# A change to a kernel

A Trainium2 kernel in raw Bass. Each change is traced through the code before it is run; then its result is given, and at the end why.

## The inputs

From the reference program:

~~~python
D_MODEL = 1024
BATCH = 1
SEQ = 512
DEPTH = 4
DEC_BATCH = 8
DEC_SEQ = 1
PAST_LEN = 4096
PAGE_SIZE = 128
N_MIXERS = 3
N_SCONV_LAYERS = (DEPTH + 2) // 3
N_RWKV_LAYERS = (DEPTH + 1) // 3
N_GLA_LAYERS = DEPTH // 3
CONV_W = 3
RMS_EPS = 1e-6
N_MOD = 6
RWKV_HEAD = 64
RWKV_HEADS = D_MODEL // RWKV_HEAD
RWKV_DECAY_LORA = 64
RWKV_A_LORA = 64
RWKV_GATE_LORA = 128
RWKV_GN_EPS = 64e-5
GLA_HEADS = 4
GLA_DK_TOTAL = D_MODEL // 2
GLA_DV_TOTAL = D_MODEL
GLA_DK = GLA_DK_TOTAL // GLA_HEADS
GLA_DV = GLA_DV_TOTAL // GLA_HEADS
GLA_GATE_RANK = 16
GLA_GATE_NORMALIZER = 16.0
GLA_CHUNK = 64
D_FF = ((8 * D_MODEL // 3 + 127) // 128) * 128
kernel_name = 'hybrid_sconv_rwkv7_gla_convffn_adaln_step'
~~~

The reference program's inputs, by name, type and shape:

~~~text
x_prompt: float32 [1, 512, 1024]
x_sample: float32 [8, 1, 1024]
state_conv_a: float32 [2, 8, 2, 1024]
state_shift_b: float32 [1, 8, 1024]
state_wkv_b: float32 [1, 8, 16, 64, 64]
state_gla_c: float32 [1, 8, 4, 128, 256]
state_conv_ffn: float32 [4, 8, 2, 2816]
c_prompt: float32 [1, 1024]
c_sample: float32 [8, 1024]
ada_w: float32 [4, 1024, 6144]
ada_b: float32 [4, 6144]
norm_g: float32 [4, 4, 1024]
sconv_w_in: float32 [2, 1024, 3072]
sconv_conv_w: float32 [2, 3, 1024]
sconv_w_out: float32 [2, 1024, 1024]
rwkv_mu: float32 [1, 6, 1024]
rwkv_w_rkv: float32 [1, 3, 1024, 1024]
rwkv_w0: float32 [1, 1024]
rwkv_w1: float32 [1, 1024, 64]
rwkv_w2: float32 [1, 64, 1024]
rwkv_a0: float32 [1, 1024]
rwkv_a1: float32 [1, 1024, 64]
rwkv_a2: float32 [1, 64, 1024]
rwkv_g1: float32 [1, 1024, 128]
rwkv_g2: float32 [1, 128, 1024]
rwkv_k_k: float32 [1, 1024]
rwkv_k_a: float32 [1, 1024]
rwkv_r_k: float32 [1, 16, 64]
rwkv_lnx_w: float32 [1, 1024]
rwkv_lnx_b: float32 [1, 1024]
rwkv_w_o: float32 [1, 1024, 1024]
gla_w_in: float32 [1, 1024, 3072]
gla_wa1: float32 [1, 1024, 16]
gla_wa2: float32 [1, 16, 512]
gla_ba: float32 [1, 512]
gla_onorm_g: float32 [1, 256]
gla_w_o: float32 [1, 1024, 1024]
ffn_w_up: float32 [4, 1024, 5632]
ffn_conv_w: float32 [4, 3, 2816]
ffn_conv_b: float32 [4, 2816]
ffn_w_down: float32 [4, 2816, 1024]
~~~

## The kernel

This version passes the check below. Parts that the changes do not touch are left out, as marked.

~~~python
import math
from contextlib import ExitStack
import concourse.bass as bass
from concourse import mybir
F32 = mybir.dt.float32
F32R = mybir.dt.float32r
ALU = mybir.AluOpType
ACT = mybir.ActivationFunctionType
AX = mybir.AxisListType
P = 128
D = 1024
TP = 512
NS = 8
T = TP + NS
HALF = T // 2
KT = D // P
DFF = 2816
FT = DFF // P
NSEQ = 1 + NS
MODT = 6 * KT
GT = 3 * KT
# ... lines 22 to 30 left out
GH = 4
# ... lines 32 to 39 left out
SPAN = 3 * TG
# ... lines 41 to 46 stand in the diff
ADA_G = GT // KT
# ... lines 48 to 54 left out
def trunk_kernel(nc, A, O, depth):
    ctx = ExitStack()
    with ctx:
        cursor = [(nc.sbuf_base + 63) // 64 * 64]
        def at(name, shape, dt, offset):
            return nc.alloc_sbuf_tensor_at(name, shape, dt, offset=offset)
# ... lines 61 to 69 left out
        u_hi = sb("u_hi", [P, KT, T], F32R)
        u_lo = sb("u_lo", [P, KT, T], F32R)
        proj = at("proj", [P, KT, T], F32, u_off)
        big_off = cursor[0]
# ... lines 74 to 76 left out
        w_raw = sb("w_raw", [P, 2, KT, P])
        w_hi_at = cursor[0]
        w_hi = sb("w_hi", [P, 2, KT, P], F32R)
        w_lo = sb("w_lo", [P, 2, KT, P], F32R)
        ada_raw = sb("ada_raw", [P, 2, ADA_W])
        vecs = sb("vecs", [P, 7 * P])
        mod_m = sb("mod_m", [P, GT, NSEQ])
        mod_f = sb("mod_f", [P, GT, NSEQ])
# ... lines 85 to 89 left out
        eps_col = sb("eps_col", [P, 1])
# ... lines 91 to 110 left out
        warm = sb("warm", [P, 1])
# ... lines 112 to 201 left out
        t_ga = at("t_ga", [8, 2, T], F32, half_off)
# ... lines 203 to 214 stand in the diff
        g_so = prod[:, 0, 0:GDV]
# ... lines 216 to 224 left out
        banks = ctx.enter_context(nc.psum_tensor("banks", [P, 8 * 512], F32))
        bank = [banks[:, i * 512:(i + 1) * 512] for i in range(8)]
        tile_ps = [(bank[0], bank[1]), (bank[2], bank[3])]
# ... lines 228 to 230 left out
        rstd_ps = (bank[5][:, 0:TP], bank[7][:, P:P + NS])
        def sem(name):
            return ctx.enter_context(nc.semaphore(name))
# ... lines 234 to 239 left out
        w_loaded = [sem(f"w_loaded{i}") for i in range(2)]
        hi_done = sem("hi_done")
        lo_done = sem("lo_done")
        block_done = sem("block_done")
        tile_free = [sem(f"tile_free{i}") for i in range(2)]
# ... lines 245 to 251 stand in the diff
        st_loaded = [sem(f"st_loaded{i}") for i in range(2)]
# ... lines 253 to 255 left out
        gate_ready = sem("gate_ready")
# ... lines 257 to 267 left out
        norm_done = sem("norm_done")
        rstd_ready, rstd_turned = sem("rstd_ready"), sem("rstd_turned")
# ... lines 270 to 276 stand in the diff
        y_right = sem("y_right")
        y_sample_out = sem("y_sample_out")
        outs_done = sem("outs_done")
        dve_step = sem("dve_step")
# ... lines 281 to 321 left out
        wkv_copied, wkv_out_done = sem("wkv_copied"), sem("wkv_out_done")
# ... lines 323 to 325 left out
        rk_ready, bonus_mm, g_mm, gated, yhi_done, xy_ready = (sem("rk_ready"), sem("bonus_mm"), sem("g_mm"),
                                                               sem("gated"), sem("yhi_done"), sem("xy_ready"))
# ... lines 328 to 370 left out
        post = 0
        pre = 0
# ... lines 373 to 399 left out
        NBLK, NUNIT = count["blk"], count["unit"]
# ... lines 401 to 412 left out
            return 2 <= h < HALVES
# ... lines 414 to 422 stand in the diff
# ... lines 423 to 428 left out
        def _(sp):
# ... lines 430 to 437 left out
            def ada_columns(h, i):
                src = A["ada_w"][h // 2].rearrange("(k p) c -> p k c", p=P)
                c0 = (h % 2) * GT * P + i // KT * ADA_W
                return src[:, i % KT, c0:c0 + ADA_W]
# ... lines 442 to 450 left out
            def load_ahead(h, i, first=0):
                sp.dma_start(ahead_of(h)[i][:, :], ada_columns(h, first + i)).then_inc(ada_pro_loaded[i], 16)
            def load_again(h):
                for i in range(6):
# ... lines 455 to 465 stand in the diff
            w = A["ada_w"][0].rearrange("(k p) c -> p k c", p=P)
            for i in range(PRO_STEPS):
                sp.dma_start(ada_pro[i % len(ada_pro)][:, :, :], w[:, :, i * PRO_T * P:(i + 1) * PRO_T * P])\
                  .then_inc(ada_pro_loaded[i], 16)
            sp.wait_ge(st_zeroed, 1)
            for p in plan:
                l, n0, q0, a0 = p["l"], p["blk"], p["unit"], p["ada"]
                j = l // 3
                if p["kind"] == "sconv":
                    w = A["sconv_w_in"][j].rearrange("(k p) c -> p k c", p=P)
                    st = A["state_conv_a"][j].rearrange("b r c -> (b r) c")
                    for it in range(p["iters"]):
                        for e in range(2):
                            m = 2 * it + e
                            q_par = e
                            load_state(q0 + m, st[:, ds(m * P, P)])
# ... lines 482 to 487 stand in the diff
# ... lines 488 to 534 left out
                elif p["kind"] == "rwkv":
# ... lines 536 to 540 left out
                    for hh in range(2):
                        sp.dma_start(O["wkv_b_prompt"][0, 0].rearrange("(j a) v k -> a v j k", a=2)[hh],
                                     wkv_out[hh * HD:(hh + 1) * HD, :, :]).then_inc(wkv_out_done, 16)
                elif p["kind"] == "out":
                    w = {0: A["sconv_w_out"][j], 1: A["rwkv_w_o"][j % 1], 2: A["gla_w_o"][j % 1]}[l % 3]
                    w = w.rearrange("(k p) c -> p k c", p=P)
# ... lines 547 to 559 stand in the diff
# ... lines 560 to 624 left out
        def _(pool):
# ... lines 626 to 671 left out
            def low(n, s):
# ... lines 673 to 678 stand in the diff
                    ins = pool.tensor_tensor(w_lo[:, s, k:k + 2, :], w_raw[:, s, k:k + 2, :],
                                             w_hi[:, s, k:k + 2, :].bitcast(F32), ALU.subtract)
                ins.then_inc(lo_done, 1)
            def tails(q, e, ready):
                pool.wait_ge(ready, q + 1)
                pool.wait_ge(tail_turned, q + 1)
                pool.tensor_tensor(tail[:, e, 0:2], gate[:, e, TP:TP + 2], ones[:, 0:2], ALU.mult).then_inc(pool_step, 1)
                pool.tensor_tensor(tail[:, e, 2:2 + NS], gate[:, e, TP + 4:GW:3], ones[:, 0:NS], ALU.mult).then_inc(tail_copied, 1)
            low_parts(0, 0)
# ... lines 688 to 694 stand in the diff
                        n, k = n0 + 6 * it + 3 * e, 3 * e
                        low(n + 2, k % 2)
# ... lines 697 to 703 left out
                    conv_tile(p["iters"] - 1, 0, True)
                    conv_tile(p["iters"] - 1, 1, False)
# ... lines 706 to 772 left out
                elif p["kind"] == "rwkv":
# ... lines 774 to 811 left out
# ... lines 812 to 820 stand in the diff
                elif p["kind"] == "out":
                    with pool.Fori(0, p["iters"]) as it:
                        for e in range(2):
                            low(n0 + 2 * it + e + 1, (e + 1) % 2)
                elif p["kind"] == "up":
                    def hidden_tile(it, e, ahead):
                        tails(q0 + 2 * it + e, e, gate_ready)
# ... lines 828 to 834 stand in the diff
                    hidden_tile(p["iters"] - 1, 1, False)
# ... lines 836 to 845 left out
        def _(act):
# ... lines 847 to 859 left out
            def high(n, s):
                act.wait_ge(w_loaded[s], 16 * half_of(n) + 16)
                act.wait_ge(block_done, n + 1)
                act.activation(w_hi[:, s, :, :], w_raw[:, s, :, :], ACT.Copy).then_inc(hi_done, 1)
# ... lines 864 to 875 left out
# ... lines 876 to 884 stand in the diff
                    if in_norms(half) and k == 1:
                        copy_sums(ADA_G * (half - 1))
                act.wait_ge(sq_used, KT * (i + 1))
                root()
# ... lines 889 to 895 left out
            def copy_sums(group):
                late = 0 if group >= ADA_G else KT
# ... lines 898 to 906 stand in the diff
                if pair is not None and pair % (KT // 2) == KT // 2 - 1:
                    copy_sums((p["ada"] - GT) // KT + pair // (KT // 2))
            def square_last(s, n, index):
                act.wait_ge(sum_ready, index + 1)
# ... lines 911 to 917 left out
            for p in plan:
                l, n0, q0, t0 = p["l"], p["blk"], p["unit"], p["tile"]
                last = p["last"]
# ... lines 921 to 927 stand in the diff
                                act.wait_ge(scaled, s + 1)
                                act.activation(dw_hi[:, s, :, :], w_raw[:, s, :, :], ACT.Copy).then_inc(hi_done, 1)
# ... lines 930 to 979 left out
                        conv_tile(it, 1, it < p["iters"] - 1)
                elif p["kind"] == "rproj":
# ... lines 982 to 1035 left out
                    def key_factor(k):
                        if k >= 2:
                            act.wait_ge(keys_ready, k - 1)
                        else:
                            act.wait_ge(sig_a, k + 1)
                        act.activation(p_f[k % 2][:, :], rw_b[:, k, :], ACT.Identity,
                                       bias=one_less_ka[:, k:k + 1], scale=vec("rwkv_k_a", k)).then_inc(knorm_done, 1)
                    def prepare(b):
# ... lines 1044 to 1059 left out
                        elif b == 5:
# ... lines 1061 to 1069 stand in the diff
                        nb = n0 + 4 + KT * i
# ... lines 1071 to 1196 left out
                elif p["kind"] == "rwkv":
# ... lines 1198 to 1308 left out
                        act.activation(gn_tmp[:, k % 2, :], rw_y[:, k, :], ACT.Square).then_inc(csq_done, 1)
# ... lines 1310 to 1321 stand in the diff
                        for e in range(2):
                            n = n0 + 2 * it + e
                            nonlocal half_of
                            half_of = lambda _n, e=e: n0 // 2 + it + (e + 1) // 2
                            high(n + 1, (e + 1) % 2)
                            if final and e:
# ... lines 1328 to 1341 stand in the diff
                        act.wait_ge(tail_copied, q + 1)
                        place_state(q, e)
                        act.wait_ge(block_done, n + 3)
                        act.activation(gate[:, e, 2:2 + HALF], tile_ps[0][0][:, 0:HALF], ACT.Copy)
                        act.activation(gate[:, e, 2 + HALF:2 + TP], tile_ps[0][1][:, 0:TP - HALF], ACT.Copy)
                        act.activation(gate[:, e, TP + 4:GW:3], tile_ps[0][1][:, TP - HALF:HALF], ACT.Copy)\
                           .then_inc(gate_ready, 1)
# ... lines 1349 to 1355 stand in the diff
                        if ahead:
                            high(n + 3, 1)
# ... lines 1358 to 1364 stand in the diff
                    hidden_tile(p["iters"] - 1, 1, False)
# ... lines 1366 to 1398 left out
        def _(pe):
# ... lines 1400 to 1417 left out
                pe.sem_inc(s, 2)
# ... lines 1419 to 1426 stand in the diff
            def ada_columns(raw, k):
                parts = raw.rearrange("p (i g c) -> p g i c", i=2, g=NG)
                for g in range(NG):
                    mm = pe.matmul(acc_ps[g * QUAD:(g + 1) * QUAD, 0:2 * P], cT[:, k, :], parts[:, g, :, :],
                                   start=(k == 0), stop=(k == KT - 1))
                mm.then_inc(ada_used, 1)
# ... lines 1433 to 1435 left out
            def ada_slot(p, slot):
# ... lines 1437 to 1443 left out
                for s in range(2):
                    ada_raw_load(h, pair, s)
# ... lines 1446 to 1465 stand in the diff
                    between()
                pe.wait_ge(lo_done, n + 3)
                for k in range(nk):
                    for half in range(2):
                        mm = pe.matmul(tile_ps[slot][half][0:width, 0:HALF], w_lo[:, s, k, 0:width],
                                       xh[:, k0 + k, half * HALF:(half + 1) * HALF], start=False, stop=stop and k == nk - 1)
                return mm.then_inc(block_done, 1)
# ... lines 1473 to 1492 left out
            def turn_state(q, qh, e):
                pe.wait_ge(st_loaded[e], 16 * qh + 16)
                pe.wait_ge(st_placed, q + 1)
                pe.transpose(st_ps[:, 0:P], st_in[:, e, :], ident[:, :]).then_inc(st_turned, 1)
            def turn_tail(q, e):
                pe.wait_ge(tail_copied, q + 3)
                pe.wait_ge(rows_copied, q + 1)
                pe.transpose(tail_ps[0:2 + NS, 0:P], tail[:, e, :], ident[:, :]).then_inc(tail_turned, 1)
# ... lines 1501 to 1523 left out
            def statistics(i, half=0):
                for k in range(KT):
                    pe.wait_ge(sq_done, KT * i + k + 1)
                    token_sums(sq[:, k % 2, :], k == 0, k == KT - 1).then_inc(sq_used, 1)
                    if in_norms(half):
                        if k == 2:
                            turn_sums(ADA_G * (half - 1), 0)
                        elif 3 <= k < 7:
                            ada_ahead(half, KT + k - 3)
            def spread_rstd(norm):
                pe.wait_ge(rstd_ready, norm + 1)
                row = lambda g: ident[:, g * QUAD:g * QUAD + 1].to_broadcast([P, P])
# ... lines 1536 to 1542 stand in the diff
# ... lines 1543 to 1564 left out
            for p in plan:
# ... lines 1566 to 1608 left out
                elif p["kind"] == "rproj":
# ... lines 1610 to 1643 left out
                    def key_rows(k):
                        pe.wait_ge(kk_ready, max(k, 1))
                        if k < 2:
                            pe.wait_ge(sig_w, KT)
                            pe.wait_ge(sig_a, KT)
                        left, right = prep_banks(k)
                        for g in range(NG):
                            out = left[:, g * TG:(g + 1) * TG] if g < NG - 1 else right[:, 0:TG]
                            for hh in range(2):
                                c = g * QUAD + 2 * k + hh
                                mm = pe.matmul(out[hh * HD:(hh + 1) * HD, :], ident[:, c:c + 1].to_broadcast([P, HD]),
                                               p_rstd[:, :], start=True, stop=True)
                        mm.then_inc(ksum_done, 1)
                    def prepare(x):
# ... lines 1658 to 1660 left out
                        elif x == 1:
# ... lines 1662 to 1670 stand in the diff
                        for it in range(KT // 2):
                            for e in range(2):
                                pe.wait_ge(tile_free[e], tb // 2 + it + 1)
# ... lines 1674 to 2100 left out
                elif p["kind"] == "out":
# ... lines 2102 to 2120 left out
                                sample_products(b)
# ... lines 2122 to 2135 stand in the diff
                                out_block(it, e)
                elif p["kind"] == "up":
                    pe.wait_ge(std_done, p["norm"])
                    def hidden_tile(it, e, first=False):
                        q = q0 + 2 * it + e
                        turn_state(q, q0 // 2 + it, e)
                        if first:
# ... lines 2143 to 2155 stand in the diff
                elif p["kind"] == "down":
                    if l + 1 < depth:
                        pe.wait_ge(mod_ready, ada_group(p))
                    def down_pair(it):
                        for e in range(2):
                            pe.wait_ge(tile_free[e], t0 // 2 + it + 1)
                            for i, (k0, nk) in enumerate(DOWN_K):
# ... lines 2163 to 2165 left out
                                if l + 1 < depth and k % 2:
                                    ada_slot(p, 3 * it + k // 2)
                                    if 3 * it + k // 2 == GT // 2 - KT:
# ... lines 2169 to 2181 stand in the diff
                for t in range(4):
# ... lines 2183 to 2187 left out
        def _(dve):
            step = [0]
            base = [0]
            def link(ins):
                step[0] += 1
                ins.then_inc(dve_step, 1)
                dve.wait_ge(dve_step, base[0] + step[0])
# ... lines 2195 to 2212 left out
            def modulation(l, half, mod):
# ... lines 2214 to 2230 left out
                dve.wait_ge(mod_ready, g + 1)
            def inverse_root(norm):
# ... lines 2233 to 2239 stand in the diff
                    inverse_root(0)
                dve.wait_ge(pro_mod_mm, i + 1)
                if i >= 2:
                    dve.wait_ge(mod_mm, (i - 1) * NG)
# ... lines 2244 to 2258 left out
            def first_gate():
                dve.wait_ge(mod_mm, 2 * GT)
                c0 = col["ada_b"] + 2 * KT
                bias = vecs[:, c0:c0 + KT].unsqueeze(2).to_broadcast([P, KT, NSEQ])
                c0 = col["norm_g"] + KT
                gain = vecs[:, c0:c0 + KT].unsqueeze(2).to_broadcast([P, KT, NSEQ])
# ... lines 2265 to 2272 stand in the diff
                link(dve.tensor_scalar(conv[:, e, 0:CWD], gate[:, e, 0:CWD], w[0], None, ALU.mult))
# ... lines 2274 to 2284 left out
            def split_hidden(e, m):
# ... lines 2286 to 2288 left out
                dve.tensor_tensor(lo, prod[:, e, :], hi.bitcast(F32), ALU.subtract).then_inc(hid_ready, 1)
# ... lines 2290 to 2296 stand in the diff
                l, n0, q0, a0, t0 = p["l"], p["blk"], p["unit"], p["ada"], p["tile"]
                if p["kind"] == "pre":
# ... lines 2299 to 2302 left out
                    def normalise(k):
                        if KT * i + k >= 2:
                            dve.wait_ge(usb_done, KT * i + k - 1)
                        times_rstd(normed[:, k % 2, :], h[:, k, :]).then_inc(norm_done, 1)
# ... lines 2307 to 2314 stand in the diff
                        dve.tensor_copy(rw_u[:, :, TP:T], s8[:, 0])
# ... lines 2316 to 2331 left out
                elif p["kind"] == "post":
                    mod, proj_x = p["mod"], p["proj"]
                    for e in range(2):
                        dve.wait_ge(tile_free[e], t0 // 2 + 1)
                    link(dve.tensor_tensor(s8[:, 0], proj_x[:, :, TP:T], mod[:, 2 * KT:3 * KT, 1:NSEQ], ALU.mult))
                    inverse_root(p["norm"])
                    rs = spread(p["norm"])
# ... lines 2339 to 2353 stand in the diff
                    with dve.Fori(0, p["iters"]) as it:
# ... lines 2355 to 2538 left out
                elif p["kind"] == "rwkv":
# ... lines 2540 to 2708 left out
                    def gate_tile(k, behind):
                        dve.wait_ge(dve_step, base[0] + step[0] - behind)
                        dve.wait_ge(g_mm, k + 1)
                        if k >= 2:
                            dve.wait_ge(xy_ready, k - 1)
                        dve.tensor_tensor(gated_sb[:, k % 2, 0:TP], rw_y[:, k, 0:TP], bank[6 + k % 2][:, :], ALU.mult)\
                           .then_inc(gated, 1)
# ... lines 2716 to 2723 left out
# ... lines 2724 to 2735 stand in the diff
                    b, s, PER = base[0], step[0], 2 * 3
# ... lines 2737 to 2748 left out
                elif p["kind"] in ("out", "down"):
# ... lines 2750 to 2771 left out
                    else:
                        with dve.Fori(0, p["iters"] - 1) as it:
                            loop_steps(4, it)
                            for e in range(2):
# ... lines 2776 to 2785 stand in the diff
# ... lines 2786 to 2814 left out
~~~

## The check

Each version is built for the chip and then run in the instruction-level simulator with its race detector on. The run must end, and the outputs must be finite and agree with the reference within bounds. A version can fail by a data race, a semaphore race, a deadlock, NaN or inf, wrong values, a read of memory that it has not written, or a refusal by the build. The simulator fills memory that was never written with NaN and refuses most reads of bytes that still belong to an earlier tile.

## Change 1, to the kernel above

~~~diff
--- before.py
+++ after.py
@@ -41,6 +41,8 @@
 NW = TP // NG
 NGW = NW + NS
 PRO_T = 4
+H_POOL = (0, 2, 4)
+H_DVE = (1, 3, 5, 6, 7)
 PRO_STEPS = 2 * KT // PRO_T
 SUM_STEP = 2
 ADA_W = KT * P
@@ -203,12 +205,14 @@
         wa2 = at("wa2", [8, 2, GH * P], F32, half_off + 2 * T * 4)
         shift_rows = at("shift_rows", [NSEQ, D], F32, big_off + 3 * slab_bytes)
         shift_in = at("shift_in", [NS, D], F32, half_off)
+        third_hi = at("third_hi", [P, KT, P], F32R, big_off + 37440)
         ahead_at = {0: [big_off + 62400 + i * 4 * ADA_W for i in range(6)],
                     2: [big_off + 3 * slab_bytes + 8192 + i * 4 * ADA_W for i in range(6)],
                     "down": [u_off + slab_bytes + i * 4 * ADA_W for i in range(4)]
                     + [big_off + 3 * slab_bytes + i * 4 * ADA_W for i in range(2)]}
         ahead = {key: [at(f"ada_ahead_{key}_{i}", [P, ADA_W], F32, o) for i, o in enumerate(offs)]
                  for key, offs in ahead_at.items()}
+        ahead_gate = ahead[0] + [at(f"ada_gate_{i}", [P, ADA_W], F32, big_off + 33280 + i * 4 * ADA_W) for i in range(2)]
         normed = prod
         usb = conv
         sq = csb
@@ -245,7 +249,6 @@
         ada_loaded = [sem(f"ada_loaded{i}") for i in range(2)]
         pro_mod_mm, pro_mod_copied = sem("pro_mod_mm"), sem("pro_mod_copied")
         ada_pro_loaded = [sem(f"ada_pro_loaded{i}") for i in range(6)]
-        first_gate_done = sem("first_gate_done")
         ada_used = sem("ada_used")
         acc_copied, mod_mm = sem("acc_copied"), sem("mod_mm")
         mod_ready = sem("mod_ready")
@@ -270,7 +273,14 @@
         usb_done = sem("usb_done")
         uhi_done, last_squared = sem("uhi_done"), sem("last_squared")
         u_ready = sem("u_ready")
-        h_ready = sem("h_ready")
+        h_ready, h_added, t_ready = sem("h_ready"), sem("h_added"), sem("t_ready")
+        def wait_h(engine, posts, k):
+            if posts == 0:
+                engine.wait_ge(h_ready, k + 1)
+            elif k in H_POOL:
+                engine.wait_ge(h_added, len(H_POOL) * (posts - 1) + H_POOL.index(k) + 1)
+            else:
+                engine.wait_ge(h_ready, KT + len(H_DVE) * (posts - 1) + H_DVE.index(k) + 1)
         sum_ready = sem("sum_ready")
         y_turned = sem("y_turned")
         y_left = sem("y_left")
@@ -414,9 +424,8 @@
         def pair_of(p, slot):
             pair = slot + (KT if in_norms(p["ada"] // GT) else 0)
             return pair if pair < GT // 2 else None
-        FIRST_GATE = KT // 2
         def raw_turn(h, pair):
-            return pair if h == 1 else GT // 2 + FIRST_GATE + (h - 2) * 6 + {3: 0, 7: 1}.get(pair, pair - 6)
+            return pair if h == 1 else GT // 2 + (h - 2) * 6 + {3: 0, 7: 1}.get(pair, pair - 6)
         def ahead_of(h):
             return ahead["down" if h % 2 else 2 if h == 6 else 0]
         def prep_banks(k):
@@ -455,11 +464,8 @@
                     sp.wait_ge(ada_used, 2 + h * GT + i + 1)
                     load_ahead(h, i, KT)
                 load_ada_pair(h, KT - 1)
-            def load_first_gate(x):
-                for s in range(2):
-                    i = 2 * x + s
-                    sp.wait_ge(ada_used, 2 + 2 * KT + GT + i - 1)
-                    sp.dma_start(ada_raw[:, s, :], ada_columns(0, 2 * KT + i)).then_inc(ada_loaded[s], 16)
+            def load_gate(i):
+                sp.dma_start(ahead_gate[i][:, :], ada_columns(0, 2 * KT + i)).then_inc(ada_pro_loaded[(i + PRO_STEPS) % 6], 16)
             def load_state(q, src):
                 sp.wait_ge(st_turned, q + 1)
                 sp.dma_start(st_in[0:2 * NS, q_par, :], src).then_inc(st_loaded[q_par], 16)
@@ -482,6 +488,8 @@
                             for i, part in enumerate((1, 2, 0)):
                                 k = 3 * e + i
                                 load_block(n0 + 6 * it + k, k % 2, w[:, :, ds((part * KT + m) * P, P)])
+                                if l == 0 and it and k % 2 == 0 and 3 * it + k // 2 - 3 < KT:
+                                    load_gate(3 * it + k // 2 - 3)
                                 if it == 0 and k == 1 and in_norms(2 * l + 1):
                                     load_again(2 * l + 1)
                                 if k % 2:
@@ -547,13 +555,13 @@
                     h = 2 * l + 2
                     for b in range(2 if l % 3 == 2 else 0, 2 * p["iters"]):
                         load_block(n0 + b, b % 2, w[:, :, b * P:(b + 1) * P])
-                        if l == 0 and b < FIRST_GATE:
-                            load_first_gate(b)
                         if b == 4 and in_norms(h):
                             load_ada_pair(h, 3)
                             sp.wait_ge(block_done, n0 + 3)
                             if l % 3 == 2:
                                 sp.wait_ge(gS_out, 16)
+                            if l == 0:
+                                sp.wait_ge(ada_used, 2 + 2 * GT)
                             for i in range(6):
                                 load_ahead(h, i)
                     if l % 3 == 2:
@@ -673,6 +681,11 @@
                 pool.wait_ge(hi_done, n + 1)
                 pool.tensor_tensor(w_lo[:, s, :, :], w_raw[:, s, :, :], w_hi[:, s, :, :].bitcast(F32),
                                    ALU.subtract).then_inc(lo_done, 1)
+            def low_third(n):
+                pool.wait_ge(hi_done, n + 1)
+                pool.wait_ge(block_done, n + 1)
+                pool.tensor_tensor(w_lo[:, 0, :, :], w_raw[:, 0, :, :], third_hi[:, :, :].bitcast(F32),
+                                   ALU.subtract).then_inc(lo_done, 1)
             def low_parts(n, s):
                 pool.wait_ge(hi_done, n + 1)
                 for k in range(0, KT, 2):
@@ -688,7 +701,13 @@
             for p in plan:
                 n0, q0 = p["blk"], p["unit"]
                 last = p["last"]
-                if p["kind"] == "post" and n0 < NBLK or p["kind"] == "pre" and p["pre"] == 0:
+                if p["kind"] == "post":
+                    if n0 < NBLK:
+                        low_parts(n0 + 1, 1)
+                    for i, k in enumerate(H_POOL):
+                        pool.wait_ge(t_ready, len(H_POOL) * p["post"] + i + 1)
+                        pool.tensor_tensor(h[:, k, 0:TP], h[:, k, 0:TP], p["proj"][:, k, 0:TP], ALU.add).then_inc(h_added, 1)
+                elif p["kind"] == "pre" and p["pre"] == 0:
                     low_parts(n0 + 1, 1)
                 elif p["kind"] == "sconv":
                     def conv_tile(it, e, ahead):
@@ -812,9 +831,9 @@
                     pool.wait_ge(bd_ready, 2 * NCH)
                     for k in range(KT):
                         pool.tensor_tensor(rw_r[:, k, :], rw_r[:, k, :], rw_k[:, k, :], ALU.mult).then_inc(rk_ready, 1)
+                    pool.wait_ge(bonus_mm, KT + 1)
+                    low_parts(n0, n0 % 2)
                     for k in range(KT):
-                        if k == 7:
-                            low(n0, n0 % 2)
                         pool.wait_ge(yhi_done, k + 1)
                         pool.tensor_tensor(u_lo[:, k, 0:TP], gated_sb[:, k % 2, 0:TP], u_hi[:, k, 0:TP].bitcast(F32),
                                            ALU.subtract).then_inc(xy_ready, 1)
@@ -828,7 +847,11 @@
                         low(n0 + 4 * it + 2 * e + 2, 0)
                         if ahead:
                             low(n0 + 4 * it + 2 * e + 3, 1)
-                    with pool.Fori(0, p["iters"] - 1) as it:
+                    tails(q0, 0, gate_ready)
+                    low_third(n0 + 2)
+                    low(n0 + 3, 1)
+                    hidden_tile(0, 1, True)
+                    with pool.Fori(1, p["iters"] - 1) as it:
                         hidden_tile(it, 0, True)
                         hidden_tile(it, 1, True)
                     hidden_tile(p["iters"] - 1, 0, True)
@@ -876,9 +899,9 @@
             def root():
                 act.activation(std[:, 0:NGW], sums_ps[:, 0:NGW], ACT.Sqrt, bias=eps_col[:, 0:1],
                                scale=1.0 / D).then_inc(std_done, 1)
-            def statistics(i, hs, half=0):
+            def statistics(i, posts, half=0):
                 for k in range(KT):
-                    act.wait_ge(h_ready, hs + k + 1)
+                    wait_h(act, posts, k)
                     if KT * i + k >= 2:
                         act.wait_ge(sq_used, KT * i + k - 1)
                     act.activation(sq[:, k % 2, :], h[:, k, :], ACT.Square).then_inc(sq_done, 1)
@@ -898,9 +921,9 @@
                 act.wait_ge(ada_used, 2 + GT + KT * (group + 1) - late)
                 act.wait_ge(mod_mm, GT + KT * group - late)
                 act.activation(acc_sb[:, :], acc_ps[:, 0:2 * P], ACT.Copy).then_inc(acc_copied, 1)
-            def copy_first_gate():
-                act.wait_ge(ada_used, 2 + GT + KT * ADA_G)
-                act.wait_ge(mod_mm, 2 * KT + GT)
+            def copy_gate_sums():
+                act.wait_ge(ada_used, 2 + 2 * GT)
+                act.wait_ge(mod_mm, 2 * GT - KT)
                 act.activation(acc_sb[:, :], acc_ps[:, 0:2 * P], ACT.Copy).then_inc(acc_copied, 1)
             def sums_behind(p, slot):
                 pair = pair_of(p, slot)
@@ -921,7 +944,10 @@
                 if p["kind"] == "pre":
                     i = p["pre"]
                     if i:
-                        statistics(i, KT * p["post"], p["half"])
+                        statistics(i, p["post"], p["half"])
+                        if p["mod"] is mod_f:
+                            act.wait_ge(w_loaded[0], 16 * (n0 // 2 + 1) + 16)
+                            act.activation(third_hi[:, :, :], w_raw[:, 0, :, :], ACT.Copy).then_inc(hi_done, 1)
                         if p["full"]:
                             act.wait_ge(block_done, n0 + 2)
                             for s in range(2):
@@ -1061,9 +1087,13 @@
                             sigmoids(7)
                             key_factor(0)
                             key_factor(1)
+                        elif b == 6:
+                            for k in range(2, KT - 2):
+                                key_factor(k)
                         else:
-                            for k in range(2 * b - 10, 2 * b - 8 + 2 * (b == 7)):
-                                key_factor(k)
+                            key_factor(KT - 2)
+                            key_factor(KT - 1)
+                            act.activation(warm[:, :], eps_col[:, :], ACT.Exp)
                     for i, dst_slab in enumerate((rw_r, rw_k, rw_v)):
                         if i == 2:
                             act.wait_ge(mixed, KT * 4)
@@ -1310,12 +1340,12 @@
                     act.wait_ge(var_mm, KT)
                     act.activation(std[:, 0:TG], bank[4][:, 0:TG], ACT.Sqrt, bias=eps_gn[:, 0:1], scale=1.0 / HD)\
                        .then_inc(gstd_done, 1)
+                    act.wait_ge(wkv_out_done, 32)
+                    half_of = lambda _n: n0 // 2
+                    high(n0, n0 % 2)
                     for k in range(KT):
                         act.wait_ge(gated, k + 1)
                         act.activation(u_hi[:, k, 0:TP], gated_sb[:, k % 2, 0:TP], ACT.Copy).then_inc(yhi_done, 1)
-                    act.wait_ge(wkv_out_done, 32)
-                    half_of = lambda _n: n0 // 2
-                    high(n0, n0 % 2)
                 elif p["kind"] == "out":
                     act.activation(warm[:, :], eps_col[:, :], ACT.Sqrt)
                     def out_pair(it, final):
@@ -1328,14 +1358,14 @@
                                 square_last(e, n, 2 * l)
                             dst = p["proj"][:, ds(2 * it + e, 1), :].rearrange("p a t -> p (a t)")
                             evacuate(None, e, n, dst).then_inc(tile_free[e], 1)
-                    with act.Fori(0, p["iters"] - 1) as it:
+                    if l == 0:
+                        out_pair(0, False)
+                        copy_gate_sums()
+                    with act.Fori(1 if l == 0 else 0, p["iters"] - 1) as it:
                         out_pair(it, False)
-                    if l == 0:
-                        copy_first_gate()
                     out_pair(p["iters"] - 1, True)
                 elif p["kind"] == "up":
-                    act.activation(warm[:, :], eps_col[:, :], ACT.Silu)
-                    def hidden_tile(it, e, ahead):
+                    def hidden_tile(it, e, ahead, first=False):
                         nonlocal half_of
                         n, q, m = n0 + 4 * it + 2 * e, q0 + 2 * it + e, 2 * it + e
                         act.wait_ge(conv_done, q + 1)
@@ -1349,7 +1379,10 @@
                         act.wait_ge(gate_ready, q + 1)
                         act.sem_inc(tile_free[0], 1)
                         half_of = lambda _n: n0 // 2 + 2 * it + e + 1
-                        high(n + 2, 0)
+                        if first:
+                            act.activation(warm[:, :], eps_col[:, :], ACT.Silu)
+                        else:
+                            high(n + 2, 0)
                         act.wait_ge(conv_done, q + 3)
                         act.activation(conv[:, e, 0:CWD], conv[:, e, 0:CWD], ACT.Silu,
                                        bias=vec("ffn_conv_b", l * FT + m)).then_inc(silu_done, 1)
@@ -1358,7 +1391,9 @@
                         rows_to_dram(q, q0 // 2 + it, e,
                                      O["conv_ffn_prompt"][l, 0, :, ds(m * P, P)],
                                      O["conv_ffn_sample"][l, :, 1, ds(m * P, P)])
-                    with act.Fori(0, p["iters"] - 1) as it:
+                    hidden_tile(0, 0, True, True)
+                    hidden_tile(0, 1, True)
+                    with act.Fori(1, p["iters"] - 1) as it:
                         hidden_tile(it, 0, True)
                         hidden_tile(it, 1, True)
                     hidden_tile(p["iters"] - 1, 0, True)
@@ -1419,8 +1454,9 @@
             pe.sem_inc(ada_used, 2 + 2 * KT)
             row_groups = ident[:, :].rearrange("p (g c) -> p g c", g=NG)[:, :, 0:NSEQ]
             def turn_sums(group, first_tile):
-                late = group < ADA_G
-                pe.wait_ge(acc_copied, group + (1 if late else 2) if group >= 0 else ADA_G + 1)
+                pe.wait_ge(acc_copied, group + 1 if group < ADA_G else group + 2)
+                turn_copied(first_tile)
+            def turn_copied(first_tile):
                 for i in range(2):
                     pe.matmul(ada_ps[:, ds((first_tile + i * NG) * NSEQ, NG * NSEQ)], acc_sb[:, i * P:(i + 1) * P],
                               row_groups, start=True, stop=True).then_inc(mod_mm, NG)
@@ -1446,20 +1482,20 @@
             def ada_ahead(h, i):
                 if i == 0:
                     pe.wait_ge(mod_ready, h)
-                    pe.wait_ge(first_gate_done, 1)
                 if i % KT >= 6:
                     ada_raw_load(h, i // 2, i % 2)
                 else:
-                    pe.wait_ge(ada_pro_loaded[i % KT], 16 * (2 * (h - 2) + i // KT + (2 if i % KT < PRO_STEPS else 1)))
+                    pe.wait_ge(ada_pro_loaded[i % KT], 16 * (2 * (h - 2) + i // KT + 3))
                     ada_columns(ahead_of(h)[i % KT][:, :], i % KT)
-            def gemm(n, s, slot, xh, xl, k0, nk, start, stop, ready=None, width=P, between=None):
+            def gemm(n, s, slot, xh, xl, k0, nk, start, stop, ready=None, width=P, between=None, high=None):
                 pe.wait_ge(hi_done, n + 1)
+                stationary = w_hi[:, s] if high is None else high
                 for k in range(nk):
                     if ready is not None:
                         pe.wait_ge(ready[0], ready[1] + k + 1)
                     for i, x in enumerate((xh, xl)):
                         for half in range(2):
-                            pe.matmul(tile_ps[slot][half][0:width, 0:HALF], w_hi[:, s, k, 0:width],
+                            pe.matmul(tile_ps[slot][half][0:width, 0:HALF], stationary[:, k, 0:width],
                                       x[:, k0 + k, half * HALF:(half + 1) * HALF],
                                       start=start and k == 0 and i == 0, stop=False)
                 if between is not None:
@@ -1536,7 +1572,8 @@
                 pe.matmul(rstd_ps[1], row(NG - 1), rstd[:, NW:NGW], start=True, stop=True).then_inc(rstd_turned, 1)
                 for g in range(NG):
                     mm = pe.matmul(rstd_ps[0][:, g * NW:(g + 1) * NW], row(g), rstd[:, 0:NW], start=True, stop=True)
-                mm.then_inc(rstd_turned, 1)
+                    if g % 2:
+                        mm.then_inc(rstd_turned, 1)
             for i in range(PRO_STEPS + 1):
                 if i == VEC_STEP:
                     spread_rstd(0)
@@ -1662,9 +1699,12 @@
                             key_sums(range(KT // 2, KT))
                         elif x < 2 + KT:
                             ranks(x - 2)
-                        elif x < 14:
+                        elif x < 13:
                             key_rows(2 * x - 20)
                             key_rows(2 * x - 19)
+                        elif x == 14:
+                            key_rows(KT - 2)
+                            key_rows(KT - 1)
                     for i in range(3):
                         x = (xb_hi, xb_lo) if i % 2 == 0 else (u_hi, u_lo)
                         nb, tb = n0 + 4 + KT * i, t0 + 4 + KT * i
@@ -2122,14 +2162,15 @@
                     elif l == 0:
                         for b in range(2 * p["iters"]):
                             out_block(b // 2, b % 2)
-                            if 1 <= b <= FIRST_GATE:
-                                for s in range(2):
-                                    pe.wait_ge(ada_loaded[s], 16 * (GT // 2 + b - 1) + 16)
-                                    if b == 1 and s == 0:
-                                        pe.wait_ge(mod_ready, 2)
-                                    ada_columns(ada_raw[:, s, :], 2 * (b - 1) + s)
-                            if b == 2 * p["iters"] - 2:
-                                turn_sums(-1, 0)
+                            if b == 0:
+                                pe.wait_ge(mod_ready, 2)
+                                for i in range(6):
+                                    pe.wait_ge(ada_pro_loaded[i], 32)
+                                for i in range(KT):
+                                    ada_columns(ahead_gate[i][:, :], i)
+                            if b == 3:
+                                pe.wait_ge(acc_copied, ADA_G + 1)
+                                turn_copied(0)
                     else:
                         with pe.Fori(0, p["iters"]) as it:
                             for e in range(2):
@@ -2143,13 +2184,20 @@
                             pe.wait_ge(tile_free[0], t0 // 2 + 1)
                             pe.wait_ge(tile_free[1], t0 // 2 + 1)
                             gemm_pair(n0, p["pre"], u_hi, u_lo, (u_ready, KT * (p["split"] - 1)))
-                        else:
-                            for part in range(2):
-                                pe.wait_ge(tile_free[part], t0 // 2 + 2 * it + e + 1)
-                                gemm(n0 + 4 * it + 2 * e + part, part, part, u_hi, u_lo, 0, KT, True, True)
+                            return
+                        for part in range(2):
+                            pe.wait_ge(tile_free[part], t0 // 2 + 2 * it + e + 1)
+                            gemm(n0 + 4 * it + 2 * e + part, part, part, u_hi, u_lo, 0, KT, True, True)
                         turn_tail(q, e)
+                    def second_states():
+                        turn_tail(q0, 0)
+                        turn_state(q0 + 1, q0 // 2, 1)
                     hidden_tile(0, 0, True)
-                    hidden_tile(0, 1)
+                    pe.wait_ge(tile_free[0], t0 // 2 + 2)
+                    gemm(n0 + 2, 0, 0, u_hi, u_lo, 0, KT, True, True, between=second_states, high=third_hi)
+                    pe.wait_ge(tile_free[1], t0 // 2 + 2)
+                    gemm(n0 + 3, 1, 1, u_hi, u_lo, 0, KT, True, True)
+                    turn_tail(q0 + 1, 1)
                     with pe.Fori(1, p["iters"]) as it:
                         for e in range(2):
                             hidden_tile(it, e)
@@ -2169,13 +2217,12 @@
                                         turn_sums((a0 - GT) // KT + ADA_G - 1, GT - KT)
                     for it in range(p["iters"]):
                         down_pair(it)
-            h_first = KT * 2 * depth
-            pe.wait_ge(h_ready, h_first + 1)
+            wait_h(pe, 2 * depth, 1)
             for k in range(KT):
                 mm = pe.transpose(bank[Y_RIGHT[k // 4]][0:NS, (k % 4) * P:(k % 4 + 1) * P], h[:, k, TP:T], ident[:, :])
             mm.then_inc(y_turned, 1)
             for k in range(KT):
-                pe.wait_ge(h_ready, h_first + k + 1)
+                wait_h(pe, 2 * depth, k)
                 if k == 4:
                     pe.wait_ge(y_sample_out, 1)
                     pe.wait_ge(y_left, 2)
@@ -2233,7 +2280,7 @@
                 dve.wait_ge(std_done, norm + 1)
                 dve.reciprocal(rstd[:, 0:NGW], std[:, 0:NGW]).then_inc(rstd_ready, 1)
             def spread(norm):
-                dve.wait_ge(rstd_turned, 2 * norm + 1)
+                dve.wait_ge(rstd_turned, 3 * norm + 1)
                 return rstd_ps[1].unsqueeze(1).to_broadcast([P, KT, NS])
             for i in range(PRO_STEPS):
                 if i == SUM_STEP:
@@ -2265,8 +2312,7 @@
                 gate_rows = mod_m[:, 2 * KT:3 * KT, :]
                 link(dve.tensor_tensor(gate_rows, ada_ps[:, 0:KT * NSEQ].rearrange("p (t s) -> p t s", s=NSEQ), bias,
                                        ALU.add))
-                dve.tensor_tensor(gate_rows, gate_rows, gain, ALU.mult).then_inc(first_gate_done, 1)
-                dve.wait_ge(first_gate_done, 1)
+                link(dve.tensor_tensor(gate_rows, gate_rows, gain, ALU.mult))
             first_modulation()
             def conv3(q, e, name, row0, m, ft):
                 w = [vec(name, row0 + j * ft + m) for j in range(3)]
@@ -2290,7 +2336,7 @@
             def spread_parts(slot):
                 return ((slice(0, SPAN), tile_ps[slot][0][:, 0:SPAN]), (slice(SPAN, T), tile_ps[slot][1][:, 0:TG]))
             def spread_all(norm):
-                dve.wait_ge(rstd_turned, 2 * norm + 2)
+                dve.wait_ge(rstd_turned, 3 * norm + 3)
             def times_rstd(out, x):
                 return dve.tensor_tensor(out[:, 0:TP], x[:, 0:TP], rstd_ps[0], ALU.mult)
             for p in plan:
@@ -2307,8 +2353,14 @@
                     if i:
                         dve.wait_ge(block_done, n0 + 2)
                     link(dve.tensor_tensor(s8[:, 0], h[:, :, TP:T], rs, ALU.mult))
+                    half = 2 * NW
+                    dve.wait_ge(rstd_turned, 3 * p["norm"] + 2)
+                    if KT * i >= 2:
+                        dve.wait_ge(usb_done, KT * i - 1)
+                    dve.tensor_tensor(normed[:, 0, 0:half], h[:, 0, 0:half], rstd_ps[0][:, 0:half], ALU.mult)
                     spread_all(p["norm"])
-                    normalise(0)
+                    dve.tensor_tensor(normed[:, 0, half:TP], h[:, 0, half:TP], rstd_ps[0][:, half:TP], ALU.mult)\
+                       .then_inc(norm_done, 1)
                     link(dve.tensor_tensor(s8[:, 0], s8[:, 0], mod[:, KT:2 * KT, 1:NSEQ], ALU.mult))
                     link(dve.tensor_tensor(s8[:, 0], s8[:, 0], mod[:, 0:KT, 1:NSEQ], ALU.add))
                     if p["full"]:
@@ -2339,15 +2391,35 @@
                     link(dve.tensor_tensor(s8[:, 0], s8[:, 0], rs, ALU.mult))
                     link(dve.tensor_tensor(h[:, :, TP:T], h[:, :, TP:T], s8[:, 0], ALU.add))
                     spread_all(p["norm"])
-                    for k in range(KT + 1):
-                        if k < KT:
-                            step[0] += 1
-                            times_rstd(proj_x[:, k, :], proj_x[:, k, :]).then_inc(dve_step, 1)
-                        if k:
-                            dve.wait_ge(dve_step, base[0] + step[0] - (k < KT))
-                            dve.scalar_tensor_tensor(h[:, k - 1, 0:TP], proj_x[:, k - 1, 0:TP],
-                                                     mod[:, 2 * KT + k - 1, 0:1], h[:, k - 1, 0:TP], ALU.mult,
-                                                     ALU.add).then_inc(h_ready, 1)
+                    scaled_at = {}
+                    def scale(k):
+                        if k in H_POOL:
+                            dve.scalar_tensor_tensor(proj_x[:, k, 0:TP], proj_x[:, k, 0:TP], mod[:, 2 * KT + k, 0:1],
+                                                     rstd_ps[0], ALU.mult, ALU.mult).then_inc(t_ready, 1)
+                            return
+                        step[0] += 1
+                        scaled_at[k] = base[0] + step[0]
+                        dve.tensor_tensor(t_ps(k), proj_x[:, k, 0:TP], rstd_ps[0], ALU.mult).then_inc(dve_step, 1)
+                    def t_ps(k):
+                        i = H_DVE.index(k) % 4
+                        return tile_ps[i // 2][i % 2][:, 0:TP]
+                    def add(k):
+                        dve.wait_ge(dve_step, scaled_at[k])
+                        dve.scalar_tensor_tensor(h[:, k, 0:TP], t_ps(k), mod[:, 2 * KT + k, 0:1], h[:, k, 0:TP],
+                                                 ALU.mult, ALU.add).then_inc(h_ready, 1)
+                    scale(0)
+                    scale(1)
+                    scale(2)
+                    add(1)
+                    scale(3)
+                    scale(4)
+                    add(3)
+                    scale(5)
+                    scale(6)
+                    add(5)
+                    scale(7)
+                    add(6)
+                    add(7)
                 elif p["kind"] == "sconv":
                     j = l // 3
                     b, s, PER = base[0], step[0], 2 * 3
@@ -2724,12 +2796,12 @@
                     link(dve.tensor_tensor(s8[:, 0], sample(rw_y), columns(5, 3 * KT * NS), ALU.mult))
                     link(dve.tensor_copy(sample(u_hi), s8[:, 0]))
                     dve.tensor_tensor(sample(u_lo), s8[:, 0], sample(u_hi).bitcast(F32), ALU.subtract)
+                    gate_tile(0, 0)
                     shifted(1)
-                    gate_tile(0, 1)
                     for k in range(2, KT):
                         scaled(k)
+                        gate_tile(k - 1, 0)
                         shifted(k)
-                        gate_tile(k - 1, 1)
                     gate_tile(KT - 1, 0)
                     link(dve.memset(gate[:, :, 0:2], 0.0))
                 elif p["kind"] == "up":
@@ -2776,10 +2848,10 @@
                                 link(square(it, e))
                                 link(dve.tensor_tensor(csb[:, 0, :], csb[:, 0, :], csb[:, 1, :], ALU.add))
                         after_loop(b, s, 4, p["iters"] - 1)
+                    if p["kind"] == "out" and l == 0:
+                        first_gate()
                     link(square(p["iters"] - 1, 0))
                     dve.tensor_tensor(csb[:, 0, :], csb[:, 0, :], csb[:, 1, :], ALU.add).then_inc(sum_ready, 1)
-                    if p["kind"] == "out" and l == 0:
-                        first_gate()
                     if p["kind"] == "down" and l + 1 < depth:
                         modulation(l + 1, 0, mod_m)
             for t in (0, 2):
~~~

### Trace

1. The hunks in order.
- Constants `H_POOL=(0,2,4)` and `H_DVE=(1,3,5,6,7)`.
- SBUF aliases `third_hi` at big_off+37440 and `ada_gate_0/1` at +33280.
- `first_gate_done` removed. `h_added`, `t_ready` and `wait_h` added.
- `raw_turn` loses its offset of 4. First-gate columns load into `ahead_gate` during sconv. The sp `out` branch waits `ada_used`.
- Pool: `low_third`, the residual adds, an earlier rwkv `low_parts`, and a peeled `up`.
- ACT: `wait_h`, the `copy_gate_sums` timing, `third_hi`, key factors regrouped, `high` moved in rwkv, and a peeled `up`.
- PE: `turn_copied`, `ada_ahead` counts, `gemm(high=)`, `rstd_turned` incremented on odd g, key rows regrouped, the gate burst, a peeled `up`, and final `wait_h`.
- DVE: counts of 3 per norm, a split first normalise, `t_ps` in PSUM tile banks, gate tiles reordered, and `first_gate` earlier.

2. Residual counts. Are they consistent with the orders of production? DVE adds 1,3,5,6,7, which matches `H_DVE.index` 0..4. Pool adds 0,2,4. With posts=1, k=1 waits `h_ready` 8+0+1=9, and k=7 waits 13. Pool k=4 waits `h_added` 3. With posts=2, k=1 waits 14. The initial eight loads are the KT term. These agree.

3. Pool operands. `h` and `p["proj"]` are SBUF, with no PSUM input. `t_ready` follows the DVE scaling of k=0,2,4 in that order, and pool waits 3*post+1..3. If `post` numbers from 0, this is one triple per post. Closed by `t_ready`.

4. `t_ps`. DVE indices are k=1→bank 0, 3→1, 5→2, 6→3, 7→bank 0 again. `scale(7)` comes after `add(3)`, whose `dve_step` wait is for `scale(3)`, issued after `add(1)`, so it overwrites only a finished stage. Each scale has one SBUF and one PSUM input (`proj_x`, `rstd_ps[0]`), and each add has one PSUM and one SBUF input. The one-PSUM-input rule holds. Both `tile_free` waits stand before the post, and the next `gemm_pair` needs `us_ready`, which follows the adds. The final transposes' bank table `Y_RIGHT` is left out, so nothing is concluded there.

5. `third_hi`. It is 8*128*4 = 4096 bytes, 37440..41536. Row size 520*4=2080 gives 37440/2080=18, so it would lie under hidden tiles 18 and 19 if the hidden tensor starts at big_off. Its writer is ACT, in a pre with `mod_f`, after statistics wait for every h column. Its readers are `low_third` and the block n0+2 gemm, before late hidden tiles. `hi_done` order is n0+2 (`third_hi`), then `high(n+3,1)` = n0+3 in the first hidden tile, then tile 1's `high(n+2,0)` = n0+4. `first=True` suppresses the duplicate n0+2. `low_third` waits `block_done` n0+3, which is the same convention as `high(n)`: n+1 means block n-2 finished, so `w_lo` slot 0 is free. The gemm waits `lo_done` n+3 as before. Counts hold.

6. Gate columns. `load_gate` receives 3*it+k//2-3 for k=0,2,4: it=1 gives 0,1,2, it=2 gives 3,4,5, it=3 gives 6,7. The semaphore is (i+4)%6: 4,5,0,1,2,3,4,5. With four prologue loads on 0..3, all six reach 32, and PE waits 32 on each. Semaphores 4 and 5 take two loads each, so 32 is the full count for both. The later base 3 gives 48 for the next load, in agreement. The two extra slots occupy 33280..41472 and `ahead[0]` occupies 62400..86976, so they are disjoint. SP waits `ada_used` 2+2*GT before refilling `ahead[0]`, which follows PE's eight column products.

7. First gate. ACT copies once `ada_used` and `mod_mm` reach their counts, and PE then turns at b=3. `first_gate` waits `mod_mm` 2*GT=48, and 2*GT-KT=40 plus two increments of NG=4 gives 48. DVE performs it before the last `sum_ready`, so later PE reuse through the norm follows it. `copy_gate_sums` follows one out pair, blocks 0 and 1; PE issues the columns right after block 0. No cycle appears there.

8. Key preparation. ACT makes 2..5 at b=6 and 6,7 at b=7. PE makes 0..5 at x=10..12 and 6,7 at x=14. The calls of `prepare` are left out, so whether x=14 occurs is not shown.

9. Pool post order. `low_parts(n0+1,1)` waits `hi_done` n0+2 before the adds. If ACT produced that only after statistics, this would be a cycle. ACT's post lines are left out, so no finding follows.

10. `rstd_turned`. PE issues one matmul to `rstd_ps[1]` (bank 7) with an increment, then g=0..3 into `rstd_ps[0]`, bank 5. TP=512 and NW=128, so g covers columns 128g..128g+127. Increments occur at g=1 and g=3, three per norm. For norm N: 3N+1 after bank 7, 3N+2 after columns 0..255, 3N+3 after all. `spread` and `spread_all` use 3N+1 and 3N+3, so the counts are right.

11. Is the new half-read safe? In pre, DVE waits `3 * p["norm"] + 2`, then reads `rstd_ps[0][:, 0:half]` with half=256. PE did not stop after g=1: g=2 and g=3 write columns 256..511 with no wait on DVE. The bytes are disjoint. However, 512 fp32 are exactly one 2 KiB bank, and `row(g)` is broadcast to `[P, P]`, so both the writes and the read cover partitions 0..127, all four quadrants. The Trainium skill's PSUM page says a TensorE write and a VectorE read in one bank and quadrant at once raise `PSUM_COLLISION`, even at disjoint columns; it says to guard by bank. The only later fence, `spread_all`, is after the half-read.

12. Could something else hold DVE until g=3? The `usb_done` wait applies only from i≥1 and names an older normalise. The `link` on `s8` needs only bank 7 and usually delays DVE, but it is not ordered with the PE matmuls. At 3N+2, g=2 and g=3 are the very next PE instructions and stream 128 fp32 columns each, while DVE wakes on g=1. The former code waited until all of bank 5 was written, so this exposure is new and recurs at every pre.

13. Rwkv tail. `gate_tile(k-1,0)` now precedes `shifted(k)` with full waits on `dve_step`, the same condition as before. ACT's `high` before the `gated` loop waits `wkv_out_done` 32, and pool waits `bonus_mm` KT+1. No printed line makes these depend on `gated`.

14. Weighing: the counts, aliases and operands traced agree. The bank 5 access in steps 11 and 12 has no ordering against the two remaining matmuls, and it comes in the first normalisation. The omitted lines in steps 4, 8 and 9 carry lesser doubt. The expected failure is a reported conflict on PSUM bank 5, before any output is compared.

Verdict before the run: it fails with a data race (chance of passing: 23 in 100).

### Result

The version failed with a data race.

~~~text
PsumBankConflict: PSUM bank conflict (core 0): DVE READ(banks) and the earlier PE WRITE(banks) both use PSUM bank 5, partitions 0-31, and nothing orders them: the earlier instruction is PE instruction #2012 and engine DVE is only synchronized with PE instructions through #2010.
Prior Instruction I-8477 :  PE Matmult out=[dt.float32@banks_set+2944:[[4096, 128], [1, 128]]] in=[dt.float32@rstd_68_set:[[520, 128], [1, 128]], dt.float32@ident_64_set+96:[[128, 128], [0, 128]]] start_tensor_calc=True stop_tensor_calc=True tile_size=(128, 128) tile_position=(0, 0)  update:S[rstd_turned]++1
Current Instruction I-26368 : DVE TensorTensor wait:S[usb_done]>=7 out=[dt.float32@prod_72_set:[[1040, 128], [1, 256]]] in=[dt.float32@h_49_set:[[4160, 128], [1, 256]], dt.float32@banks_set+2560:[[4096, 128], [1, 256]]] op=AluOpType.mult 
~~~

## Trying a fix

Steps 11 and 12 found this fault. The message's PE #2012 writes `banks` from byte 2944, which is 2560 plus 384: the g=3 matmul in bank 5. DVE, ordered only through #2010, the g=1 increment, reads 256 columns there. The first half must wait for all four matmuls.

~~~diff
--- before.py
+++ after.py
@@ -2355,9 +2355,8 @@
                     link(dve.tensor_tensor(s8[:, 0], h[:, :, TP:T], rs, ALU.mult))
                     half = 2 * NW
-                    dve.wait_ge(rstd_turned, 3 * p["norm"] + 2)
+                    spread_all(p["norm"])
                     if KT * i >= 2:
                         dve.wait_ge(usb_done, KT * i - 1)
                     dve.tensor_tensor(normed[:, 0, 0:half], h[:, 0, 0:half], rstd_ps[0][:, 0:half], ALU.mult)
-                    spread_all(p["norm"])
                     dve.tensor_tensor(normed[:, 0, half:TP], h[:, 0, half:TP], rstd_ps[0][:, half:TP], ALU.mult)\
                        .then_inc(norm_done, 1)
~~~

`spread_all` waits for `3 * norm + 3`, the increment on g=3, so every write to bank 5 is ordered before either half is read. The three increments per norm stay, and so do the counts that `spread` and `spread_all` expect. PE needs nothing from the first half to issue g=3, so no cycle arises. The remaining risk is a later fault hidden so far, in the key rows, the rwkv tail or the final transposes, whose lines are partly left out. Chance of passing: 77 in 100.

The patched version failed with a data race.

~~~text
PsumBankConflict: PSUM bank conflict (core 0): PE WRITE(banks) and the earlier DVE WRITE(banks) both use PSUM bank 1, partitions 0-31, and nothing orders them: the earlier instruction is DVE instruction #2053 and engine PE is only synchronized with DVE instructions through #2052. Two engines may not access one 2048-byte PSUM bank within the same 32-partition quadrant at the same time, reads included and whether or not their bytes overlap (here partitions 0-127 on DVE and 0-127 on PE): the bank is one single-ported RAM per partition and the hardware does not arbitrate. On trn2 the NEFF runs to completion and NRT reports TRAINIUM_NC_ERROR_TYPE_PSUM_COLLISION (NRT_EXEC_COMPLETED_WITH_ERR, code 1004), a colliding read can return corrupted data and a colliding Activation or DVE write is mostly dropped; measured for every pairing of a PE write, an Activation read or write and a DVE read or write in one block, clean across quadrants and across banks. Order the two with a semaphore wait, or put them on different banks. (neuron-cc's scheduler fences such pairs, in a pass concourse does not ru
~~~

### A second try, on top of the first

The conflict on bank 5 is no longer reported; another one, which it hid, now shows. DVE #2053 writes bank 1, and PE writes it knowing DVE only through #2052. In the post, `scale(3)` puts `t_ps(3)` in bank 1 right after `add(1)`. After the last post, PE passes `wait_h(pe, 2 * depth, 1)`, which counts only `add(1)`, and `wait_h` for k=0, which counts Pool's add. So #2052 is likely `add(1)`, and the writer on partitions 0-127 likely a left-out transpose of column block 0. The new `t_ps` set this off: formerly the post kept its products in SBUF. `scale(7)` returns to bank 0 too, so a repair has to order PE after the whole DVE sequence. Waiting for k=`KT - 1`, whose `add(7)` comes last, does that without moving any stage.

~~~diff
--- before.py
+++ after.py
@@ -2218,5 +2218,5 @@
                     for it in range(p["iters"]):
                         down_pair(it)
-            wait_h(pe, 2 * depth, 1)
+            wait_h(pe, 2 * depth, KT - 1)
             for k in range(KT):
                 mm = pe.transpose(bank[Y_RIGHT[k // 4]][0:NS, (k % 4) * P:(k % 4 + 1) * P], h[:, k, TP:T], ident[:, :])
~~~

For k=7 the wait is `h_ready` at 8 + 5 * (2 * depth - 1) + 5, the last increment of the last post, so all of DVE's accesses to `t_ps` and `rstd_ps` precede any final transpose. The per-column waits still cover Pool's adds. The last post needs nothing from those transposes in the printed lines, so a cycle is unlikely. Earlier posts are followed by statistics over every column before the next block. The doubt is whether the PE write is indeed in the final part. Chance of passing: 85 in 100.

The patched version passed the check.

The run confirms that ordering PE after `add(7)` clears the second report; the patched version was not run on a chip. That the PE write lies in the final part was a guess at left-out lines, which the pass bears out. The 2944 of the first message counts fp32 elements, not bytes: bank 5 begins at element 5 * 512 = 2560, and g=3 starts 384 columns later. It is also too strict that a repair has to order PE after the whole DVE sequence: each bank needs only its own last DVE access, which is `add(3)` for bank 1, `add(5)` for bank 2, `add(6)` for bank 3 and `add(7)` for bank 0. Which of these banks the final transposes write stands in left-out lines, and the one wait for `add(7)` covers them all. The patches cure both faults. They give up the early half-read, so `if g % 2:` and the split serve nothing, and any overlap of final transposes with DVE's residual adds. Were `Y_RIGHT` outside banks 0 to 3, the longer wait could stand before the second loop. No run tested the last patch alone.

## Why change 1 failed

The rule comes from the Trainium skill's PSUM page: a PE write and a VectorE access in one bank and quadrant must be ordered, even at disjoint columns.

In the passing kernel a single increment after the g loop and the `2 * norm + 2` wait ordered all four writes to bank 5 before `normalise(0)`.

The second fault falls under the same rule, two DVE and PE writes this time. The earlier post kept its products in `proj_x`, in SBUF, so a PE wait for one column of `h` was enough at the end. With `t_ps` in banks 0 to 3, that wait says only that one column is finished, not that DVE has left the banks. The guard of a bank needs the last DVE access to that bank, and `add(7)` comes after them all.

A chip would be exposed too: the page reports error 1004 and wrong data for colliding readers, and a colliding VectorE write mostly dropped. Whether either pair overlaps in a given cycle is not run.

The trace in hindsight. The forecast was right. Step 11 decided it, and step 12 found no other order. Step 14 is false where it says "it comes in the first normalisation", if that means norm 0: `usb_done` ≥7 gives KT*i-1=7, so i=1, a later pre. Step 12's "recurs at every pre" is likely false as well, since pre i=0 drew no report; its norm 0 is spread in the prologue, with deciding lines left out. The trace named no second fault, but step 4 checked `t_ps` against the next `gemm_pair` and left the final transposes open, which is likely where the second report arose. The doubts of steps 8 and 9 did not come true: the patched version keeps those hunks and passed.

To carry over. When a wait is moved earlier so that VectorE reads part of a PSUM tile, or an intermediate is moved into PSUM, check that every access by another engine to the same bank and quadrant is ordered either before VectorE's access or after it; disjoint columns do not separate them, and a wait for one column's result does not cover the bank unless that result comes with or after VectorE's last access to that bank.
